# A change to a kernel

A Trainium2 kernel in raw Bass. Each change is traced through the code before it is run; then its result is given, and at the end why.

## The inputs

From the reference program:

~~~python
D_MODEL = 1024
BATCH = 1
SEQ = 256
DEPTH = 2
CTX_LEN = 256
GRID_W = 64
MLA_HEADS = 4
QK_NOPE = 64
QK_ROPE = 32
V_DIM = 64
Q_LORA = 256
KV_LORA = 128
ATTN_W = MLA_HEADS * V_DIM
Q_BLOCK = 128
ROPE_BASE = 10000.0
AXIS_DIM = QK_ROPE // 2
AXIS_FREQS = AXIS_DIM // 2
CONV_W = 256
CONV_K = 31
FOURIER_W = 256
FOURIER_GROUPS = 4
FOURIER_GDIM = FOURIER_W // FOURIER_GROUPS
SGU_W = 256
SGU_GROUPS = 4
SGU_GDIM = SGU_W // SGU_GROUPS
CHUNK = 128
MIX_W = ATTN_W + CONV_W + FOURIER_W + SGU_W
Q_OFF = 0
KV_OFF = Q_OFF + Q_LORA
ROPE_OFF = KV_OFF + KV_LORA
CONV_OFF = ROPE_OFF + QK_ROPE
FOUR_OFF = CONV_OFF + 2 * CONV_W
SGU_OFF = FOUR_OFF + FOURIER_W
GATE_OFF = SGU_OFF + 2 * SGU_W
IN_DIM = GATE_OFF + MIX_W
RMS_EPS = 1e-6
LN_EPS = 1e-5
N_MIX_HEADS = 16
HEAD_DIM = D_MODEL // N_MIX_HEADS
N_HEADS_DIL = 6
DILATED_PAIRS = ((128, 1), (512, 4), (2048, 16))
N_HEADS_DIFF = 4
DIFF_QK_DIM = HEAD_DIM // 2
N_HEADS_SB = 6
D_IN = sum(IN_SIZES)
D_FF = 2816
NORM_EPS = 1e-6
def setup_inputs(seed=0):
    out = dict(first_inputs(seed))
    for name, value in second_inputs(seed + 1).items():
        if name != "x":
            out[name + "_2"] = value
    return out
def setup_inputs(seed=0):
    import zlib
    import numpy as np
    out = dict(_drawn_inputs(seed))
    spreads = {}
    factors = {'ctx': 4.5,
     'b_ada': 3.865,
     'norm_g': 5.325,
     'q_norm_g': 8.0,
     'kv_norm_g': 8.0,
     'conv_b': 8.0,
     'conv_ln_g': 8.0,
     'conv_ln_b': 35.131,
     'b_pw': 25.939,
     'b_fourier': 23.341,
     'sgu_ln_g': 8.0,
     'sgu_ln_b': 8.0,
     'diff_subln_gain_2': 14.577}
    for name, (base, spread) in spreads.items():
        noise = np.random.default_rng([zlib.crc32(name.encode()), seed]).standard_normal(out[name].shape)
        drawn = base * np.exp(spread * noise) if base else spread * noise
        out[name] = __import__('jax').numpy.asarray(drawn.astype(out[name].dtype))
    for name, factor in factors.items():
        out[name] = (out[name] * factor).astype(out[name].dtype)
    return out
~~~

## The kernel

This version passes the check below. Parts that the changes do not touch are left out, as marked.

~~~python
from contextlib import ExitStack
import numpy as np
import concourse.bass as bass
from concourse import mybir
F32 = mybir.dt.float32
F32R = mybir.dt.float32r
ACT = mybir.ActivationFunctionType
ALU = mybir.AluOpType
AXX = mybir.AxisListType.X
P = 128
D = 1024
KD = D // P
T = 256
TT = 512
# ... lines 15 to 17 left out
NOPE = 64
ROPE = 32
QK = NOPE + ROPE
# ... lines 21 to 24 left out
FG_DIM = 64
# ... lines 26 to 50 left out
    def done(self, stage, *key):
        s = self.sem(stage)
        self.counts[stage] = self.counts.get(stage, 0) + 1
        self.table[(stage,) + key] = self.counts[stage]
        return s, 1
    def at(self, stage, *key):
        return self.sem(stage), self.table.get((stage,) + key, 1)
def constants():
# ... lines 59 to 61 left out
    ident = np.eye(P, dtype=f)
# ... lines 63 to 66 left out
    scale = 1.0 / np.sqrt(T * FG_DIM)
# ... lines 68 to 88 left out
    out["k_base"] = np.concatenate([ident, ones, heads2, ntri, -ones, pick, add4, swap4, full, gap, dft_d, dft_n, rope], 1).astype(f)
# ... lines 90 to 106 left out
def projection_banks():
    out = []
    for L in range(2):
        names = [(n, j) for n in "agq" for j in range(2)] + [("kv",), ("kr",)]
        names += [(n, j) for n in "fu" for j in range(2)]
        names += [("v", t) for t in range(4 if L == 0 else 2)] + [("gate", j) for j in range(8)]
        out.append({(n if len(n) > 1 else n[0]): (i + (0 if L else 1)) % 4 for i, n in enumerate(names)})
    return out
PB = projection_banks()
ADA_START = [(0, s) for s in (0, 4, 2, 6)]
ADA_LATER = [(0, 8), (0, 10)] + [(1, s) for s in range(0, 8, 2)]
ADA_NEXT = [(1, 8), (1, 10)]
ADA_PAIRS = ADA_START + ADA_LATER + ADA_NEXT
# ... lines 120 to 126 stand in the diff
             ((10, 12), "qk", (7, 9)), ((13, 14), "v", (3, 4)), ((15, 18), "qk", (10, 13)), ((16, 19), "qk", (11, 14)), ((17, 20), "qk", (12, 15)), ((21, 22), "v", (5, 6))]
PROJ2, PB2 = [], {}
for s, (_, kind, blocks) in enumerate(MIX_SLOTS):
    if kind == "qk":
        PROJ2 += [(2 * s + q, kind, (b,), (0, 1)) for q, b in enumerate(blocks)]
# ... lines 132 to 139 left out
def program(nc, I, out, table):
    ctx = ExitStack()
    with ctx:
# ... lines 143 to 145 left out
        done, at = M.done, M.at
# ... lines 147 to 151 left out
        X = sb("residual", [P, 2, D])
        KB = sb("const_base", [P, C_FIRST])
        vec = sb("vectors", [P, 3, P])
        vT = sb("vectors_T", [P, 3, P])
        ada = sb("ada", [P, 2, 24, 2])
        adag = sb("ada_gain", [P, KD, 2])
        stat = sb("stat", [P, 64])
        eps = sb("eps", [P, 4])
        gain_row = sb("gain_row", [P, D])
        ytmp = sb("scaled_out", [P, 2, 512])
# ... lines 162 to 171 left out
        hT, hL = twins("hT", [P, KD, TT], "hT_low", [P, KD, TT], first)
# ... lines 173 to 175 left out
        GB = gate_row[:, :, :]
# ... lines 177 to 234 left out
        ident, ones = KB[:, C_ID:C_ID + P], KB[:, C_ONES:C_ONES + P]
# ... lines 236 to 242 left out
        B = [ctx.enter_context(nc.psum_tensor(f"bank{i}", [P, 512], F32)) for i in range(8)]
# ... lines 244 to 247 left out
        def XN(t):
            return xn_blocks[:, (t + 1) % 4, :]
        def x_half(L, t, hf):
            return at("x_added", L, t, hf) if (t, hf) in ADDED[L] else at("x_updated", "b1", L, t, hf)
        def xt(t):
            return X[:, t, :] if t < 2 else XC[:, t - 2, :]
# ... lines 254 to 258 left out
        def add(name, items):
# ... lines 260 to 270 left out
        for L in range(2):
# ... lines 272 to 307 left out
        for L in range(2):
# ... lines 309 to 357 left out
        def _(sp):
# ... lines 359 to 372 left out
            sp.dma_start(KB[:, 0:P], I["k_base"][:, 0:P]).then_inc(M.sem("vec_loaded"), 16)
            sp.dma_start(KB[:, C_PICK:C_FULL], I["k_base"][:, C_PICK:C_FULL]).then_inc(M.sem("vec_loaded"), 16)
            n_first = base[("ffn", 0)]
            for n in range(n_first):
                fill(n, *SLOTS[n])
                if n == WIN[0, 0]:
                    sp.dma_start(KB[:, P:C_PICK], I["k_base"][:, P:C_PICK]).then_inc(M.sem("ones_loaded"), 16)
# ... lines 380 to 401 left out
            for t in range(2):
                for hf in range(2):
                    sp.wait_ge(*at("x_new", 5, t, hf))
                    cut = slice(hf * 512, (hf + 1) * 512)
                    sp.dma_start(out[0].rearrange("(t p) d -> t p d", p=P)[t][:, cut], X[:, t, cut]).then_inc(M.sem("stored"), 16)
# ... lines 407 to 409 left out
        def _(pool):
# ... lines 411 to 431 left out
            def layer(L):
# ... lines 433 to 440 left out
                for t in range(nq // P):
# ... lines 442 to 444 left out
                    pool.tensor_tensor(VN[:, t, :], VN[:, t, :], sgu_row[:, 1, :], ALU.add).then_inc(*done("v_affine", "ready", L, t))
# ... lines 446 to 459 left out
                for t in range(nq // P):
                    for n in range(2):
                        if (t, n) in ADDED[L]:
                            continue
                        pool.wait_ge(*at("out_scaled", "b1", L, t, n))
                        x = xt(t)[:, n * 512:(n + 1) * 512]
                        pool.tensor_tensor(x, x, ytmp[:, n, :], ALU.add).then_inc(*done("x_updated", "b1", L, t, n))
# ... lines 467 to 489 left out
        def _(act):
            A = act.activation
            for t in range(2):
                act.dma_start(X[:, t, :], I["x"][0].rearrange("(t p) d -> t p d", p=P)[t]).then_inc(M.sem("x_loaded"), 16)
# ... lines 494 to 512 left out
            def gate_copy(L, v, hf):
                act.wait_ge(*at("gate_rows", L, v, hf))
                A(GB[:, v, hf * 512:(hf + 1) * 512], B[GATE_BANK[L][v, hf]][:, :], ACT.Copy).then_inc(*done("gate_row_ready", L, v, hf))
            def norm(site, tiles):
                for t in tiles:
                    if site == ("b1", 0):
                        A(XN(t), xt(t), ACT.Square, accum_out=stat[:, t:t + 1]).then_inc(*done("sum_squares", *site, t))
                        act.wait_ge(*at("sum_squares", *site, t))
                        A(stat[:, 8 + t:9 + t], stat[:, t:t + 1], ACT.Sqrt, bias=eps[:, 0:1], scale=1.0 / D).then_inc(*done("rms_ready", *site, t))
                        continue
                    for hf in range(2):
                        act.wait_ge(*x_half(0, t, hf))
                        A(krot, xt(t)[:, hf * 512:(hf + 1) * 512], ACT.Square, accum_out=stat[:, 2 * t + hf:2 * t + hf + 1]).then_inc(*done("sum_squares", *site, t, hf))
                        act.wait_ge(*at("sum_squares", *site, t, hf))
                        if hf == 0:
# ... lines 528 to 541 stand in the diff
                        split_high(1)
                    act.wait_ge(*at("x_T", "b1", L, c))
                    act.wait_ge(*at("ada_ready", L, c // 4))
                    A(hT[:, c, 0:T], B[XB[L][c]][:, 0:T], ACT.Identity, scale=adag[:, c, 0:1], bias=ada[:, L, c, 0:1])
                    A(hT[:, c, T:TT], B[XB[L][c]][:, T:TT], ACT.Identity, scale=adag[:, c, 1:2], bias=ada[:, L, c, 1:2]).then_inc(*done("hT_ready_act", "b1", L, c))
                    if L == 0:
                        act.wait_ge(*at("hT_ready_act", "b1", 0, c))
                        A(hH[:, c, :], hT[:, c, :], ACT.Copy).then_inc(*done("first_high", "input", c))
                        act.wait_ge(*at("hT_ready_dve", "b1", 0, c + 1))
                        A(hH[:, c + 1, :], hT[:, c + 1, :], ACT.Copy).then_inc(*done("first_high", "input", c + 1))
# ... lines 552 to 554 left out
                for j in range(2):
                    act.wait_ge(*at("proj", L, "a", j))
                    if L:
                        act.wait_ge(*at("conv_tap", L - 1, j, CONV_K - 1))
                    else:
                        act.wait_ge(*at("set_up"))
                    src = B[PB[L]["a", j]][:, 0:nq].rearrange("p (s n) -> p s n", n=T)
# ... lines 562 to 567 stand in the diff
                    if L == 0 and j == 0:
                        split_high(6)
                if L:
                    ada_copy(*ADA_NEXT[0])
# ... lines 572 to 577 left out
                act.wait_ge(*at("proj", L, "kv"))
                A(kvp, B[PB[L]["kv"]][:, :], ACT.Copy)
                A(sq[:, 2, :], B[PB[L]["kv"]][:, :], ACT.Square).then_inc(*done("kv_part_ready", L))
# ... lines 581 to 589 left out
                A(rq[:, 0, 0:nq], B[4][:, 0:nq], ACT.Sqrt, bias=eps[:, 2:3], scale=float(QK) / 256).then_inc(*done("q_root", L))
                act.wait_ge(*at("kv_square_sum", L))
                A(rq[:, 1, :], B[5][:, :], ACT.Sqrt, bias=eps[:, 0:1], scale=1.0 / 128).then_inc(*done("kv_root", L))
# ... lines 593 to 621 left out
                A(stat[:, 40:40 + nq // P], stat[:, 33:33 + 2 * (nq // P):2], ACT.Sqrt, bias=eps[:, 1:2]).then_inc(*done("v_root", L))
                act.wait_ge(*at("conv_var", L))
                act.wait_ge(*at("q_latent", L, 1))
                A(rq[:, 0, 0:nq], B[5][:, 0:nq], ACT.Sqrt, bias=eps[:, 1:2], scale=1.0 / 256).then_inc(*done("conv_root", L))
                gate_silu(3)
                gate_silu(4)
                for q in range(2):
                    act.wait_ge(*at("conv_normalised", L, q))
                    A(csg[:, q, 0:nq], cacc[:, q, 0:nq], ACT.Silu, scale=vT[:, L, R_CLG + q:R_CLG + q + 1], bias=vT[:, L, R_CLB + q:R_CLB + q + 1]).then_inc(*done("conv_act", L, q))
# ... lines 631 to 650 left out
                def weights(i):
                    seg, h, par = UNITS[i] + (i % 2,)
                    keys = TT if seg == 0 else T
                    for qt in range(2):
                        act.wait_ge(*at("neg_max", L, seg, h, qt))
                        A(Pm[par][:, qt, 0:keys], B[qt][:, 0:keys], ACT.Exp, bias=stat[:, 16 + 2 * par + qt:17 + 2 * par + qt], accum_out=stat[:, 20 + 2 * par + qt:21 + 2 * par + qt]).then_inc(*done("exp_ready", L, seg, h, qt))
# ... lines 657 to 676 left out
                if L == 0:
                    for v, hf in ((0, 1), (1, 0), (1, 1)):
                        gate_copy(0, v, hf)
                    split_high(23)
                    branch_high(0)
# ... lines 682 to 687 stand in the diff
                    act.wait_ge(s_used, step(U - SPLIT + 1, j, 6))
                A(unit_in(WH, U), unit_source(U), ACT.Copy).then_inc(s_high, 1)
            layer(0)
            layer(1)
            A(stat[:, 60:61], eps[:, 0:1], ACT.Sqrt)
# ... lines 693 to 695 left out
            for t in range(2):
                for hf in range(2):
                    cut = slice(hf * 512, (hf + 1) * 512)
                    act.wait_ge(*x_half(1, t, hf))
                    A(XN2[:, t, cut], X[:, t, cut], ACT.Square, accum_out=stat[:, 2 * t + hf:2 * t + hf + 1]).then_inc(*done("final_squares", t, hf))
                    if hf == 0:
                        act.wait_ge(*at("final_squares", t, 0))
                        A(stat[:, 28 + t:29 + t], stat[:, 2 * t:2 * t + 1], ACT.Identity, bias=eps[:, 0:1], scale=1.0 / D).then_inc(*done("final_squares", t, "scaled"))
                act.wait_ge(*at("final_squares", t, 1))
                A(stat[:, 8 + t:9 + t], stat[:, 2 * t + 1:2 * t + 2], ACT.Sqrt, bias=stat[:, 28 + t:29 + t], scale=1.0 / D).then_inc(*done("final_root", t))
            def x_square(i, t, hf):
                act.wait_ge(*(at("x_new", i - 1, t, hf) if i else at("final_scaled", t, hf)))
                A(XN2[:, t, hf * 512:(hf + 1) * 512], X[:, t, hf * 512:(hf + 1) * 512], ACT.Square, accum_out=stat[:, 2 * t + hf:2 * t + hf + 1]).then_inc(*done("sum_squares", "site", i, t, hf))
            def site_norm(i):
                for hf in range(2):
                    x_square(i, 0, hf)
                for c in range(KD):
                    act.wait_ge(*at("x_T", "site", i, c if c < 4 else 4 + c % 2))
# ... lines 714 to 716 left out
                    A(HH[:, c, :], B[X_BANK[c]][:, half * T:(half + 1) * T], ACT.Copy, scale=vT[:, 2, R_PRE + 8 * i + c:R_PRE + 8 * i + c + 1]).then_inc(*done("input_high", i, c))
# ... lines 718 to 720 left out
                A(stat[:, 8:10], stat[:, 6:8], ACT.Sqrt).then_inc(*done("rms_ready", "site", i))
# ... lines 722 to 727 left out
            def site_tail(i):
                for t in range(2):
# ... lines 730 to 732 left out
                    for hf in range(2):
                        act.wait_ge(*y_out(i, t, hf))
                        A(unread, B[4 + 2 * t + hf][:, :], ACT.Square, accum_out=stat[:, 32 + 2 * t + hf:33 + 2 * t + hf]).then_inc(*done("y_squares", i, t, hf))
                        if hf == 0:
                            act.wait_ge(*at("y_squares", i, t, 0))
                            A(stat[:, 36 + t:37 + t], stat[:, 32 + 2 * t:33 + 2 * t], ACT.Identity, bias=e, scale=by).then_inc(*done("y_squares", i, t, "scaled"))
                    act.wait_ge(*at("y_squares", i, t, 1))
                    A(stat[:, 38 + t:39 + t], stat[:, 33 + 2 * t:34 + 2 * t], ACT.Sqrt, bias=stat[:, 36 + t:37 + t], scale=by).then_inc(*done("y_root", i, t))
# ... lines 741 to 791 left out
            def mix(i, n):
# ... lines 793 to 809 left out
                def fractions(*heads):
# ... lines 811 to 813 left out
                    for h in heads:
                        act.wait_ge(*at("z_part", "abs", n, h))
                        A(ZE[:, h, :], ZE[:, h, :], ACT.Exp, scale=-1.0).then_inc(*done("z_part", "exp", n, h))
# ... lines 817 to 845 left out
                for h in range(N_SB):
                    act.wait_ge(*at("z_part", "exp", n, h))
                    A(ZE[:, h, :], ZE[:, h, :], ACT.Ln, bias=1.0).then_inc(*done("z_part", "ln", n, h))
                projected(22, 24)
                act.wait_ge(*at("ob_part", "copied", n))
                A(unread, unread, ACT.Sqrt, bias=eps[:, 0:1]).then_inc(*done("ob_part", "root", n))
# ... lines 852 to 857 left out
                A(stat[:, 60:61], eps[:, 0:1], ACT.Sqrt)
                for U in range(u0 + 32, u0 + 32 + EARLY):
                    high(U)
            for i, (kind, n) in enumerate(SITES):
# ... lines 862 to 869 left out
        def _(dve):
            TS, STT, TTn, CP = dve.tensor_scalar, dve.scalar_tensor_tensor, dve.tensor_tensor, dve.tensor_copy
            dve.wait_ge(*at("vec_transposed"))
            CP(vT[:, :, :], B[0][:, 0:384].rearrange("p (b n) -> p b n", b=3)).then_inc(*done("vec_T", 0))
            def scale_rows(site, tiles):
                for t in tiles:
                    dve.wait_ge(*at("rms_ready", *site, t))
# ... lines 877 to 883 stand in the diff
                TTn(ada[:, m, b0:b1, :], B[7][:, c:c + 2 * (b1 - b0)].rearrange("p (b v) -> p b v", v=2), vT[:, m, b0:b1].unsqueeze(2).to_broadcast([P, b1 - b0, 2]), ALU.add).then_inc(*done(stage, m))
            def modulation(L, half):
                ab, lo = "p (a b) v -> p a b v", 4 * half
                if L == 0:
                    dve.wait_ge(*at("ada_T", *ADA_START[1 + 2 * half]))
                elif half == 0:
# ... lines 890 to 892 left out
                bias = vT[:, L, 0:16].rearrange("p (a b) -> p a b", a=2)[:, :, lo:lo + 4].unsqueeze(3).to_broadcast([P, 2, 4, 2])
                TTn(ada[:, L, 0:16, :].rearrange(ab, a=2)[:, :, lo:lo + 4, :], rows, bias, ALU.add).then_inc(*done("ada_biased", L, half))
                dve.wait_ge(*at("ada_biased", L, half))
                STT(adag[:, lo:lo + 4, :], ada[:, L, 8 + lo:12 + lo, :], 1.0, vT[:, L, R_NORM + lo:R_NORM + lo + 4].unsqueeze(2).to_broadcast([P, 4, 2]), ALU.add, ALU.mult).then_inc(*done("ada_ready", L, half))
            def split_low(u):
                dve.wait_ge(*at("first_high", "weight", u))
                TTn(first_low(u), first_raw(u), first_high(u).bitcast(F32), ALU.subtract).then_inc(*done("first_low", "weight", u))
# ... lines 900 to 912 stand in the diff
                    dve.wait_ge(*at("ada_ready", L, c // 4))
                    dve.wait_ge(*at("x_T", "b1", L, c))
                    TS(hT[:, c, 0:T], B[XB[L][c]][:, 0:T], adag[:, c, 0:1], ada[:, L, c, 0:1], ALU.mult, ALU.add)
                    TS(hT[:, c, T:TT], B[XB[L][c]][:, T:TT], adag[:, c, 1:2], ada[:, L, c, 1:2], ALU.mult, ALU.add).then_inc(*done("hT_ready_dve", "b1", L, c))
                    if L == 0 and c == 5:
                        split_low(1)
                    if L == 0:
                        for q in (c - 1, c):
                            dve.wait_ge(*at("first_high", "input", q))
                            dve.wait_ge(*at("hT_ready_act" if q % 2 == 0 else "hT_ready_dve", "b1", 0, q))
                            TTn(hL[:, q, :], hT[:, q, :], hH[:, q, :].bitcast(F32), ALU.subtract).then_inc(*done("first_low", "input", q))
# ... lines 924 to 940 left out
                TTn(krot[NOPE:QK, 0:T], B[6][NOPE:QK, 0:T], rcos, ALU.mult).then_inc(*done("key_rope", "cos", L))
                CP(krot[NOPE:QK, T:TT], B[6][NOPE:QK, T:TT]).then_inc(*done("key_rope", "copied", L))
                TTn(ropet[NOPE:QK, 0:T], B[7][NOPE:QK, 0:T], rsin, ALU.mult).then_inc(*done("key_rope", "sin", L))
                dve.wait_ge(*at("key_rope", "cos", L))
                dve.wait_ge(*at("key_rope", "sin", L))
                TTn(krot[NOPE:QK, 0:T], krot[NOPE:QK, 0:T], ropet[NOPE:QK, 0:T], ALU.add).then_inc(*done("key_rope", "ready", L))
# ... lines 947 to 968 left out
                for j in range(2):
                    dve.wait_ge(*at("conv_tap", L, j, CONV_K - 1))
                    STT(cacc[:, j, 0:nq], B[4][:, 0:nq], -1.0 / 256, cacc[:, j, 0:nq], ALU.mult, ALU.add).then_inc(*done("conv_centred", L, j))
# ... lines 972 to 980 left out
                dve.reciprocal(rq[:, 1, :], rq[:, 1, :]).then_inc(*done("inverse", "kv", L))
                dve.wait_ge(*at("inverse", "kv", L))
# ... lines 983 to 986 left out
                for t in range(nt):
                    dve.wait_ge(*at("v_copied", L, t))
                    TS(VN[:, t, :], VN[:, t, :], stat[:, 32 + 2 * t:33 + 2 * t], stat[:, 40 + t:41 + t], ALU.subtract, ALU.mult).then_inc(*done("v_normalised", L, t))
# ... lines 990 to 997 left out
                for j in range(2):
                    dve.wait_ge(*at("conv_square", L, j))
                    TTn(cacc[:, j, 0:nq], cacc[:, j, 0:nq], rq[:, 0, 0:nq], ALU.mult).then_inc(*done("conv_normalised", L, j))
# ... lines 1001 to 1003 left out
                for m in range(2):
                    dve.wait_ge(*at("fourier_out", L, m))
                    dve.wait_ge(*at("sg_ready", L, 4 + m))
                    STT(SG[:, 4 + m, 0:nq], B[4 + m][:, 0:nq], vT[:, L, R_BF + m:R_BF + m + 1], SG[:, 4 + m, 0:nq], ALU.add, ALU.mult).then_inc(*done("four_branch", L, m))
                for m in range(2):
                    dve.wait_ge(*at("conv_out", L, m))
                    STT(SG[:, 2 + m, 0:nq], B[6 + m][:, 0:nq], vT[:, L, R_BPW + m:R_BPW + m + 1], SG[:, 2 + m, 0:nq], ALU.add, ALU.mult).then_inc(*done("conv_branch", L, m))
                for m in range(2):
                    dve.wait_ge(*at("sgu_mixed", L, m))
                    dve.wait_ge(*at("u_gated", L, m))
                    TTn(SG[:, 6 + m, 0:nq], B[4 + m][:, 0:nq], U[:, m, 0:nq], ALU.mult).then_inc(*done("sgu_branch", L, m))
                for j in range(2):
# ... lines 1016 to 1018 left out
                    part = ropet[NOPE:QK, :].rearrange("p (h n) -> p h n", h=2)
                    TTn(qn, qc, rcos.unsqueeze(1).to_broadcast([ROPE, 2, T]), ALU.mult).then_inc(*done("query_rope", "cos", L, j))
# ... lines 1021 to 1023 left out
                    TTn(part, B[j][NOPE:QK, :].rearrange("p (h n) -> p h n", h=2), rsin.unsqueeze(1).to_broadcast([ROPE, 2, T]), ALU.mult).then_inc(*done("query_rope", "sin", L, j))
                    dve.wait_ge(*at("query_rope", "sin", L, j))
                    dve.wait_ge(*at("query_rope", "cos", L, j))
                    TTn(qn, qn, part, ALU.add).then_inc(*done("query_rope", "ready", L, j))
# ... lines 1028 to 1036 left out
                def row_scale(i):
# ... lines 1038 to 1043 left out
                    for qt in range(2):
                        TS(Pm[par][:, qt, 0:keys], Pm[par][:, qt, 0:keys], stat[:, 24 + 2 * par + qt:25 + 2 * par + qt], None, ALU.mult).then_inc(*done("p_ready", L, seg, h, qt))
                def gated_heads(p):
# ... lines 1047 to 1050 left out
                    TTn(sl, src, sl, ALU.mult).then_inc(*done("attn_ready", L, seg, j))
# ... lines 1052 to 1071 left out
                    for u in range(24, 30):
                        split_low(u)
                if L:
                    for unit in range(EARLY):
# ... lines 1076 to 1096 stand in the diff
                    for j in range(2):
                        accv = cacc[:, j, 0:nseg * T].rearrange("p (s n) -> p s n", n=T)
                        src = CG[:, j, 0:nseg, k:k + T]
                        w = vT[:, L, R_CW + 2 * k + j:R_CW + 2 * k + j + 1]
                        if k == 0:
                            dve.wait_ge(*at("glu_ready", L, j))
                            TS(accv, src, w, vT[:, L, R_CB + j:R_CB + j + 1], ALU.mult, ALU.add).then_inc(*done("conv_tap", L, j, k))
                        else:
                            dve.wait_ge(*at("conv_tap", L, j, k - 1))
                            STT(accv, src, w, accv, ALU.mult, ALU.add).then_inc(*done("conv_tap", L, j, k))
                    yield
            def low(U, j=None):
                dve.wait_ge(s_high, step(U + 1, j, 6))
                TTn(unit_in(WL, U), unit_source(U), unit_in(WH, U).bitcast(F32), ALU.subtract).then_inc(s_low, 1)
# ... lines 1111 to 1113 left out
            for t in range(2):
# ... lines 1115 to 1117 left out
                for hf in range(2):
                    cut = slice(hf * 512, (hf + 1) * 512)
                    STT(X[:, t, cut], X[:, t, cut], stat[:, 12 + t:13 + t], gain_row[:, cut], ALU.mult, ALU.mult).then_inc(*done("final_scaled", t, hf))
            def lambda_sums():
                dve.wait_ge(M.sem("base_loaded"), 64)
                for m in range(2):
                    for q in range(2):
                        last = dve.tensor_tensor_reduce(out=S2[:, m, q * 32:q * 32 + 32], in0=lam_in[:, m, q * 64:q * 64 + 32], in1=lam_in[:, m, q * 64 + 32:q * 64 + 64], scale=1.0, scalar=0.0, op0=ALU.mult, op1=ALU.add, accum_out=lamv[:, m, q:q + 1])
                    last.then_inc(*done("lambda_part", "sums", m))
            def lambdas():
                for m in range(2):
# ... lines 1129 to 1131 left out
                    TS(lamv[:, m, 5:6], vT[:, 2, R_SUB + m:R_SUB + m + 1], 1.0 - init, None, ALU.mult).then_inc(*done("lambda_part", "gain", m))
# ... lines 1133 to 1137 left out
            def inverse(i):
# ... lines 1139 to 1141 left out
                TTn(stat[:, 6:8], stat[:, 0:4:2], stat[:, 1:4:2], ALU.add).then_inc(*done("x_mean", "sum", i))
                dve.wait_ge(*at("x_mean", "sum", i))
                TS(stat[:, 6:8], stat[:, 6:8], 1.0 / D, eps[:, 0:1], ALU.mult, ALU.add).then_inc(*done("x_mean", "ready", i))
                if SITES[i][0] == "ffn":
                    dve.wait_ge(*at("x_mean", "ready", i))
                    TS(stat[:, 10:12], stat[:, 6:8], 4 * RMS_EPS, None, ALU.mult).then_inc(*done("eps_scaled", i))
# ... lines 1148 to 1153 left out
            def site_tail(i):
                def gained(t, hf):
# ... lines 1156 to 1158 left out
                    TTn(XN2[:, t, cut], B[4 + 2 * t + hf][:, :], gain_row[:, cut], ALU.mult).then_inc(*done("y_gained", i, t, hf))
                def update(t):
# ... lines 1161 to 1164 left out
                    for hf in range(2):
                        cut = slice(hf * 512, (hf + 1) * 512)
                        dve.wait_ge(*at("y_gained", i, t, hf))
                        STT(X[:, t, cut], XN2[:, t, cut], sc, X[:, t, cut], ALU.mult, ALU.add).then_inc(*done("x_new", i, t, hf))
# ... lines 1169 to 1172 left out
            def ffn(i, n):
# ... lines 1174 to 1177 left out
                def gate_scaled(par, ready, j=None):
                    dve.wait_ge(s_added, step(ready - n, j, 2))
                    TTn(gsum[:, par, :], gsum[:, par, :], norm_row, ALU.mult).then_inc(s_gate, 1)
# ... lines 1181 to 1186 left out
                def multiplied(par, ready, j=None):
                    dve.wait_ge(s_up, step(ready - n, j, 2))
                    dve.wait_ge(s_silu, step(ready, j, 2))
                    TTn(hbuf[:, par, :], hbuf[:, par, :], sgate[:, par, :], ALU.mult).then_inc(s_h, 1)
# ... lines 1191 to 1193 left out
                def hidden_low(par, ready, to=None):
                    to = par if to is None else to
                    dve.wait_ge(s_hh, ready)
                    TTn(HBL[:, to, :], hbuf[:, par, :], HBH[:, to, :].bitcast(F32), ALU.subtract).then_inc(s_hl, 1)
# ... lines 1198 to 1239 left out
                TTn(gsum[:, 1, :], B[2][:, 0:T], norm_row, ALU.mult).then_inc(s_gate, 1)
# ... lines 1241 to 1243 left out
                TTn(hbuf[:, 1, :], B[3][:, 0:T], sgate[:, 1, :], ALU.mult).then_inc(s_h, 1)
# ... lines 1245 to 1247 left out
            def mix(i, n):
# ... lines 1249 to 1297 left out
                def softplus(h):
                    dve.wait_ge(*at("z_part", "ln", n, h))
                    if h < 4:
                        STT(ZP[:, h, :], B[Z_BANK[h]][:, 0:384], 0.0, ZE[:, h, :], ALU.max, ALU.add).then_inc(*done("softplus_ready", n, h))
                    else:
                        dve.wait_ge(*at("z_positive", n, h))
                        TTn(ZP[:, h, :], ZP[:, h, :], ZE[:, h, :], ALU.add).then_inc(*done("softplus_ready", n, h))
                def log_weight(h):
                    dve.wait_ge(*at("z_less_sum", n, h))
                    STT(ZE[:, h, :], B[h % 4][:, 0:384], 0.0, gap, ALU.min, ALU.add).then_inc(*done("log_weight", n, h))
# ... lines 1308 to 1384 left out
                for h in (4, 5):
                    dve.wait_ge(*at("z_part", "abs", n, h))
                    TS(ZP[:, h, :], B[Z_BANK[h]][:, 0:384], 0.0, None, ALU.max).then_inc(*done("z_positive", n, h))
# ... lines 1388 to 1420 left out
        def _(pe):
            mm, tr = pe.matmul, pe.transpose
            readers = {b: [] for b in range(8)}
            def hand_over(b, *reads):
                old, readers[b] = readers[b], list(reads)
                return old
# ... lines 1427 to 1457 left out
            def three(o, lhs, rhs, start, stop):
                for m, (x, y) in enumerate(((0, 0), (0, 1), (1, 0))):
                    last = mm(o, lhs(x), rhs(y), start=start and m == 0, stop=stop and m == 2, skip_group_check=True)
                return last
            def gate_rows(L, v, hf):
                pe.wait_ge(*at("gates_biased", L))
                for r in hand_over(GATE_BANK[L][v, hf], ("gate_row_ready", L, v, hf)):
                    pe.wait_ge(*at(*r))
                for c in range(4):
                    last = mm(B[GATE_BANK[L][v, hf]][:, c * P:(c + 1) * P], ada[:, L, 16 + 4 * hf + c, v:v + 1].to_broadcast([P, P]), ident, start=True, stop=True)
                last.then_inc(*done("gate_rows", L, v, hf))
            def layer(L):
                nq = TT if L == 0 else T
                nt = nq // P
                def x_transposes(cs):
                    for c in cs:
                        for r in hand_over(XB[L][c], ("hT_ready_act" if c % 2 == 0 else "hT_ready_dve", "b1", L, c)):
                            pe.wait_ge(*at(*r))
                    for t in range(4):
                        pe.wait_ge(*at("x_scaled", "b1", L, t))
                        for c in cs:
# ... lines 1479 to 1487 stand in the diff
                        pe.wait_ge(*at(*r))
                    for g in range(4):
                        last = tr(B[5][:, g * P:(g + 1) * P], w_s[:, g, :], ident)
                    last.then_inc(*done("ws_transposed", L))
                if L == 0:
                    ada_products(*ADA_START[0])
                    ada_half(*ADA_START[1], 0)
                    x_transposes([0, 1])
                    ada_half(*ADA_START[1], 1)
                    ada_transposes(*ADA_START[0])
                    x_transposes([2, 3])
                    ada_transposes(*ADA_START[1])
                    ada_half(*ADA_START[2], 0)
                    x_transposes([4])
# ... lines 1502 to 1504 left out
                    x_transposes([5])
                    ada_half(*ADA_START[3], 1)
                    x_transposes([7])
                    ada_transposes(*ADA_START[3])
                    x_transposes([6])
                    for r in hand_over(2):
# ... lines 1511 to 1518 stand in the diff
                    bank = PB[0][name if j is None else key]
                    for r in hand_over(bank, reader):
                        pe.wait_ge(*at(*r))
                    pe.wait_ge(*at("first_low", "weight", u))
                    w = (first_high(u), first_low(u))
                    for k in range(KD):
                        last = three(B[bank][:, :], lambda x: w[x][:, k, :], lambda y: hs[y][:, k, :], k == 0, k == KD - 1)
                    last.then_inc(*done("proj", 0, *key))
                def first_two():
# ... lines 1528 to 1531 left out
                    for k, j in [(k, j) for ks in (range(0, 4), range(4, 6), range(6, 8)) for j in range(2) for k in ks]:
# ... lines 1533 to 1536 left out
                        last = three(B[PB[0]["a", j]][:, :], lambda x: w[j][x][:, k, :], lambda y: hs[y][:, k, :], k == 0, k == KD - 1)
                        if k == KD - 1:
                            last.then_inc(*done("proj", 0, "a", j))
                def project(name, j, n, lhs, out_rows, ncol, reader, first=False):
                    if L == 0:
                        project_split(name, j, {"g": 2, "q": 4, "kv": 6, "f": 8, "u": 10, "gate": 14}[name] + (j or 0), reader)
                        return
                    key = (name,) if j is None else (name, j)
                    bank = PB[L][name if j is None else key]
                    for r in hand_over(bank, reader):
                        pe.wait_ge(*at(*r))
# ... lines 1548 to 1554 stand in the diff
                def col(n, w, a, m):
                    return lambda k: cols(n, w)[:, k, a:a + m]
                allp = slice(0, P)
                def sq_sums():
# ... lines 1559 to 1569 left out
                def key_rope(n):
# ... lines 1571 to 1573 left out
                    if L == 0:
                        for m in range(2):
                            for k in range(KD):
                                last = mm(b[32 * (k % 4):32 * (k % 4) + 32, :], cols(n, 160)[:, k, P:P + ROPE], hs[m][:, k, :].bitcast(F32), start=(m == 0 and k < 4), stop=(m == 1 and k >= 4), skip_group_check=True)
                    else:
                        for k in range(KD):
                            last = mm(b[32 * (k % 4):32 * (k % 4) + 32, :], cols(n, 160)[:, k, P:P + ROPE], hT[:, k, :], start=(k < 4), stop=(k >= 4), skip_group_check=True)
# ... lines 1581 to 1610 left out
                for name, s, rd in (("a", 0, "a_ready"), ("g", 1, "conv_gate_ready"), ("q", 2, "q_part_ready")):
                    n = WIN[L, s]
                    pe.wait_ge(*filled(n))
                    if L == 0 and s == 0:
                        first_two()
# ... lines 1616 to 1621 stand in the diff
                pe.wait_ge(*filled(n))
                project("kv", None, n, col(n, 160, 0, P), allp, TT, ("kv_part_ready", L))
                key_rope(n)
                if L:
# ... lines 1626 to 1641 left out
                for t in range(nt):
# ... lines 1643 to 1645 left out
                    if L == 0:
                        pe.wait_ge(*at("first_low", "weight", 13))
                        w = (FH[:, 0:2, :].rearrange("p u (k n) -> p k u n", k=KD), ring_low[:, n % RING, :].rearrange("p (k u n) -> p k u n", k=KD, u=2))
                        o = b[:, 0:256].rearrange("p (u n) -> p u n", u=2)
                    for k in range(KD):
                        if L == 0:
                            last = three(o, lambda x: hs[x][:, k, t * P:(t + 1) * P], lambda y: w[y][:, k], k == 0, k == KD - 1)
# ... lines 1653 to 1758 left out
                def transposes(i, qt):
                    seg, h = UNITS[i]
                    bank = 2 + qt if L == 0 else 2
# ... lines 1762 to 1767 left out
                def weighted(p):
                    seg, j = UNITS[2 * p][0], UNITS[2 * p][1] // 2
                    k0, nk = (0, 4) if seg == 0 else (2, 2)
                    bank, c = (4 + j, 0) if L == 0 else (3, j * T)
# ... lines 1772 to 1847 left out
            def site_norm(i):
                def warm(count):
                    for _ in range(count):
                        mm(B[0][:, :], ident, KB[:, 0:512], start=True, stop=True)
# ... lines 1852 to 2136 left out
    for L in range(2):
# ... lines 2138 to 2148 left out
        I = {n: nc.dram_tensor("in_" + n, v.shape, _mybir.dt.from_np(v.dtype), kind="ExternalInput").ap() for n, v in arrays.items()}
# ... lines 2150 to 2157 left out
~~~

## The check

Each version is built for the chip and then run in the instruction-level simulator with its race detector on. The run must end, and the outputs must be finite and agree with the reference within bounds. A version can fail by a data race, a semaphore race, a deadlock, NaN or inf, wrong values, a read of memory that it has not written, or a refusal by the build. The simulator fills memory that was never written with NaN and refuses most reads of bytes that still belong to an earlier tile.

## Change 1, to the kernel above

~~~diff
--- before.py
+++ after.py
@@ -120,7 +120,8 @@
 ADA_BANK = {pair: 5 + i % 2 if pair in ADA_START else 6 for i, pair in enumerate(ADA_PAIRS)}
 ADA_ROW = {pair: i % 2 for i, pair in enumerate(ADA_PAIRS)}
 XB = ((1, 2, 0, 3, 4, 3, 5, 0), (0, 1, 2, 3, 4, 5, 6, 7))
-ADDED = [{(2, 1), (3, 1)}, {(1, 1)}]
+ADDED = [{(0, 1), (1, 1)}, {(1, 1)}]
+XT2 = [[((0, 2), 0), ((1, 3), 1), ((4, 6), 2), ((5, 7), 3)], [((0, 2), 4), ((1, 3), 5), ((4, 6), 7), ((5, 7), 5)]]
 GATE_BANK = [{(0, 0): 6, (0, 1): 7, (1, 0): 6, (1, 1): 7}, {(0, 0): 6, (0, 1): 7}]
 YB = [{(t, h): 2 * t + h for t in range(4) for h in range(2)}, {(t, h): 4 + 2 * t + h for t in range(2) for h in range(2)}]
 MIX_SLOTS = [((2, 3), "qk", (2, 3)), ((0, 1), "qk", (0, 1)), ((4, 5), "qk", (4, 5)), ((6, 7), "v", (0, 1)), ((9, 11), "qk", (6, 8)), ((8, 23), "v", (2, 7)),
@@ -528,14 +529,25 @@
                             A(stat[:, 28 + t:29 + t], stat[:, 2 * t:2 * t + 1], ACT.Identity, bias=eps[:, 0:1], scale=1.0 / D).then_inc(*done("sum_squares", *site, t, "scaled"))
                     act.wait_ge(*at("sum_squares", *site, t, "scaled"))
                     A(stat[:, 8 + t:9 + t], stat[:, 2 * t + 1:2 * t + 2], ACT.Sqrt, bias=stat[:, 28 + t:29 + t], scale=1.0 / D).then_inc(*done("rms_ready", *site, t))
+            def second_input(part, pairs):
+                for q in pairs:
+                    chunks, bank = XT2[part][q]
+                    act.wait_ge(*at("x_T", "b1", 1, part, q))
+                    act.wait_ge(*at("ada_ready", 1, 1))
+                    for n, c in enumerate(chunks):
+                        A(hT[:, c, part * T:(part + 1) * T], B[bank][:, n * T:(n + 1) * T], ACT.Identity, scale=adag[:, c, part:part + 1], bias=ada[:, 1, c, part:part + 1]).then_inc(*done("hT_ready_act", "b1", 1, part, c))
             def layer(L):
                 nq = TT if L == 0 else T
-                norm(("b1", L), range(4))
-                if L == 0:
+                if L == 0:
+                    norm(("b1", 0), range(4))
                     ada_copy(*ADA_START[0])
                     ada_copy(*ADA_START[1])
-                for c in range(0, KD, 2):
-                    if L == 0 and c == 4:
+                else:
+                    norm(("b1", 1), range(2))
+                    second_input(0, (0, 2))
+                    norm(("b1", 1), range(2, 4))
+                for c in range(0, KD, 2) if L == 0 else ():
+                    if c == 4:
                         ada_copy(*ADA_START[2])
                         ada_copy(*ADA_START[3])
                         split_high(0)
@@ -562,6 +574,8 @@
                     A(CG[:, j, 0:nq // T, PAD:PAD + T], src, ACT.Copy).then_inc(*done("a_ready", L, j))
                     if L == 0:
                         split_high(4 + j)
+                if L:
+                    second_input(1, (0, 2))
                 for j in range(2):
                     act.wait_ge(*at("proj", L, "g", j))
                     A(csg[:, j, 0:nq], B[PB[L]["g", j]][:, 0:nq], ACT.Sigmoid).then_inc(*done("conv_gate_ready", L, j))
@@ -682,6 +696,7 @@
                     branch_high(1)
                     for u in range(24, 30):
                         split_high(u)
+                    A(stat[:, 60:61], eps[:, 0:1], ACT.Sqrt)
             def high(U, j=None):
                 act.wait_ge(*at_slot(UNITS2[U][0], j))
                 if U >= SPLIT:
@@ -877,7 +892,7 @@
                     dve.reciprocal(stat[:, 12 + t:13 + t], stat[:, 8 + t:9 + t]).then_inc(*done("inverse", "rms", *site, t))
                     dve.wait_ge(*at("inverse", "rms", *site, t))
                     if site == ("b1", 1):
-                        dve.wait_ge(*at("y_ready", "b1", 0, 3 if t == 3 else 2, 1))
+                        dve.wait_ge(*(at("y_ready", "b1", 0, 3, 1) if t == 3 else at("wout_used", 0, 3, 0)))
                     TS(XN(t), xt(t), stat[:, 12 + t:13 + t], None, ALU.mult).then_inc(*done("x_scaled", *site, t))
             def biased(m, b0, b1, stage):
                 c = 64 * m + 2 * b0
@@ -900,13 +915,37 @@
             def branch_low(b):
                 dve.wait_ge(*at("first_high", "branch", b))
                 TTn(SGL[:, b, :], SG[:, b, :], SGH[:, b, :].bitcast(F32), ALU.subtract).then_inc(*done("first_low", "branch", b))
+            def out_scaled(L, t, hf):
+                dve.wait_ge(*at("y_ready", "b1", L, t, hf))
+                dve.wait_ge(*at("gate_row_ready", L, t // 2, hf))
+                if t:
+                    dve.wait_ge(*x_half(L, t - 1, hf))
+                elif L:
+                    dve.wait_ge(*x_half(0, 3, hf))
+                TTn(ytmp[:, hf, :], B[YB[L][t, hf]][:, :], GB[:, t // 2, hf * 512:(hf + 1) * 512], ALU.mult).then_inc(*done("out_scaled", "b1", L, t, hf))
+                if (t, hf) in ADDED[L]:
+                    x = xt(t)[:, hf * 512:(hf + 1) * 512]
+                    dve.wait_ge(*at("out_scaled", "b1", L, t, hf))
+                    TTn(x, x, ytmp[:, hf, :], ALU.add).then_inc(*done("x_added", L, t, hf))
+            def second_input(part, pairs):
+                for q in pairs:
+                    chunks, bank = XT2[part][q]
+                    dve.wait_ge(*at("x_T", "b1", 1, part, q))
+                    dve.wait_ge(*at("ada_ready", 1, 1))
+                    for n, c in enumerate(chunks):
+                        TS(hT[:, c, part * T:(part + 1) * T], B[bank][:, n * T:(n + 1) * T], adag[:, c, part:part + 1], ada[:, 1, c, part:part + 1], ALU.mult, ALU.add).then_inc(*done("hT_ready_dve", "b1", 1, part, c))
             def layer(L):
                 nq = TT if L == 0 else T
                 nt = nq // P
                 if L == 0:
                     scale_rows(("b1", 0), range(4))
                     modulation(0, 0)
-                for c in range(1, KD, 2):
+                else:
+                    second_input(0, (1, 3))
+                    out_scaled(0, 3, 1)
+                    scale_rows(("b1", 1), range(2, 4))
+                    second_input(1, (1, 3))
+                for c in range(1, KD, 2) if L == 0 else ():
                     if L == 0 and c == 5:
                         modulation(0, 1)
                         split_low(0)
@@ -1076,21 +1115,10 @@
                         low(unit)
                 for t in range(nt):
                     for hf in range(2):
-                        dve.wait_ge(*at("y_ready", "b1", L, t, hf))
-                        dve.wait_ge(*at("gate_row_ready", L, t // 2, hf))
-                        if t:
-                            dve.wait_ge(*x_half(L, t - 1, hf))
-                        elif L:
-                            dve.wait_ge(*x_half(0, 3, hf))
-                        TTn(ytmp[:, hf, :], B[YB[L][t, hf]][:, :], GB[:, t // 2, hf * 512:(hf + 1) * 512], ALU.mult).then_inc(*done("out_scaled", "b1", L, t, hf))
-                        if (t, hf) in ADDED[L]:
-                            x = xt(t)[:, hf * 512:(hf + 1) * 512]
-                            dve.wait_ge(*at("out_scaled", "b1", L, t, hf))
-                            TTn(x, x, ytmp[:, hf, :], ALU.add).then_inc(*done("x_added", L, t, hf))
-                    if L == 0 and t == 2:
-                        scale_rows(("b1", 1), range(1))
-                if L == 0:
-                    scale_rows(("b1", 1), range(1, 4))
+                        if (L, t, hf) != (0, 3, 1):
+                            out_scaled(L, t, hf)
+                        if L == 0 and (t, hf) in ((1, 1), (2, 0)):
+                            scale_rows(("b1", 1), [hf ^ 1])
             def conv_steps(L):
                 nseg = 2 if L == 0 else 1
                 for k in range(CONV_K):
@@ -1479,9 +1507,22 @@
                             last = tr(B[XB[L][c]][:, t * P:(t + 1) * P], XN(t)[:, c * P:(c + 1) * P], ident)
                             if t == 3:
                                 last.then_inc(*done("x_T", "b1", L, c))
+                def second_transposes(part, pairs):
+                    for q in pairs:
+                        chunks, bank = XT2[part][q]
+                        for r in hand_over(bank, ("hT_ready_act" if q % 2 == 0 else "hT_ready_dve", "b1", 1, part, chunks[1])):
+                            pe.wait_ge(*at(*r))
+                    for t in range(2):
+                        pe.wait_ge(*at("x_scaled", "b1", 1, 2 * part + t))
+                        for q in pairs:
+                            chunks, bank = XT2[part][q]
+                            for n, c in enumerate(chunks):
+                                last = tr(B[bank][:, n * T + t * P:n * T + (t + 1) * P], XN(2 * part + t)[:, c * P:(c + 1) * P], ident)
+                            if t:
+                                last.then_inc(*done("x_T", "b1", 1, part, q))
                 def warm(count):
                     for _ in range(count):
-                        mm(B[2][:, :], ident, X[:, 0, 0:512], start=True, stop=True)
+                        mm(B[0 if L else 2][:, :], ident, KB[:, 0:512] if L else X[:, 0, 0:512], start=True, stop=True)
                 def spatial_transposes():
                     pe.wait_ge(M.sem("small_loaded"), SW * (L + 1))
                     for r in hand_over(5, ("wsT_ready", L)):
@@ -1511,8 +1552,10 @@
                         pe.wait_ge(*at(*r))
                     warm(2)
                 else:
-                    x_transposes(range(6))
-                    x_transposes(range(6, KD))
+                    for r in hand_over(0):
+                        pe.wait_ge(*at(*r))
+                    warm(2)
+                    second_transposes(0, range(4))
                 hs = (hH, hL)
                 def project_split(name, j, u, reader):
                     key = (name,) if j is None else (name, j)
@@ -1548,7 +1591,9 @@
                     b = B[bank]
                     for k in range(KD):
                         if first:
-                            pe.wait_ge(*at("hT_ready_act" if k % 2 == 0 else "hT_ready_dve", "b1", L, k))
+                            pe.wait_ge(*at("hT_ready_act" if k % 2 == 0 else "hT_ready_dve", "b1", 1, 0, k))
+                        if name == "kv" and k in (6, 7):
+                            pe.wait_ge(*at("hT_ready_act" if k == 6 else "hT_ready_dve", "b1", 1, 1, k))
                         last = mm(b[out_rows, 0:ncol], lhs(k), hT[:, k, 0:ncol], start=(k == 0), stop=(k == KD - 1))
                     last.then_inc(*done("proj", L, *key))
                     return last
@@ -1616,6 +1661,8 @@
                         continue
                     for j in range(2):
                         project(name, j, n, col(n, 256, j * P, P), allp, nq, (rd, L, j), (name, j) == ("a", 0))
+                        if L and name == "g":
+                            second_transposes(1, (0, 1, 2) if j == 0 else (3,))
                     if L:
                         ada_half(*ADA_NEXT[s // 2], s % 2)
                 n = WIN[L, 3]
~~~

### Trace

**Step 1. Hunks in order.**
- Constants: `ADDED[0]` becomes `{(0,1),(1,1)}`. `XT2` puts part 0 in banks 0,1,2,3 and part 1 in banks 4,5,7,5.
- ACT: `second_input` is new. Layer 1 norms tiles 0-1, writes part 0 of `hT`, then norms 2-3.
- ACT: `second_input(1, (0, 2))` goes after the `a` copies.
- ACT: a Sqrt into `stat[:, 60:61]` ends layer 0.
- DVE: `scale_rows` for `("b1", 1)` waits on `wout_used` 0,3,0 for t below 3.
- DVE: `out_scaled` becomes a function and `second_input` is new. (0,3,1) moves into layer 1, with the rows of tiles 2-3 after it.
- DVE: the output loop scales row 0 after (1,1) and row 1 after (2,0).
- PE: `second_transposes` is new, and `warm` in layer 1 uses B[0] and KB.
- PE: layer 1 starts with `second_transposes(0, range(4))`.
- PE: `project` waits on the new `hT_ready` keys.
- PE: part 1 transposes follow g0 (q 0,1,2) and g1 (q 3).

**Step 2. ADDED and ytmp.** Pool skips `ADDED[0]`, so it now updates (2,1) and (3,1), and DVE adds (0,1) and (1,1). `out_scaled(0,1,1)` waits on `x_half(0,0,1)`, which is `x_added`. `out_scaled(0,2,1)` waits on `x_added` 0,1,1, and `out_scaled(0,3,1)` on `x_updated` 0,2,1. In layer 1, t=0, `x_half(0,3,1)` is Pool's update. Each half of `ytmp` is reused only after its consumer.

**Step 3. Does the early row scaling close a cycle?** DVE stops after (1,1) on `rms_ready` for tile 0. ACT needs x halves (0,0) and (0,1), both fed already, and the end of its layer 0, which holds gate copies and splits that y needs anyway. For `wout_used` 0,3,0, tile 3 of y is in banks 6 and 7, whose last readers are `gate_row_ready`, so it needs no later `out_scaled`. Row 1 then needs (1,0) from Pool and (1,1) from DVE, both issued. The increment of `wout_used` and the memory under `xn_blocks` are in lines left out; nothing printed contradicts the wait.

**Step 4. Start of layer 1.** PE empties bank 0 through `hand_over(0)`, then warms from `KB[:, 0:512]`. Ident, ones, heads2 and ntri would fill that at 128 columns each, and `site_norm` reads the same span; the widths are left out. The transposes write `n*256 + t*128`, so columns 0-511 of one bank. Banks 0-3 were last read by `out_scaled` of tiles 0 and 1, as `YB[0]` gives. ACT drains q 0 and 2 (chunks 0,2,4,6), DVE q 1 and 3 (1,3,5,7). The reader key is `chunks[1]`, the later of each pair on one engine, so it covers the bank.

**Step 5. Cycle through the delayed (3,1)?** DVE `second_input(0, ...)` needs `x_T` part 0, which needs `x_scaled` 0 and 1 from DVE's layer 0. After it `out_scaled(0,3,1)` frees Pool's last update. ACT `norm(range(2, 4))` needs that update, and stands after ACT's own part 0 work. DVE's scaling of rows 2 and 3 needs ACT's roots. The chain goes forward only.

**Step 6. Projection a and g.** In `PB[1]`, a0=1, a1=2, g0=3, g1=0, q0=1, q1=2, kv=3, kr=0. a0 waits on DVE chunk 3, a1 on ACT chunk 6, g0 on DVE chunk 7, g1 on ACT chunk 2, all of part 0. `ncol` is 256, so only columns 0-255 of `hT` are read, and a0 waits for every k of part 0. After g0, q 0,1,2 take banks 4, 5 and 7, whose old readers are `out_scaled` 0,2,0, 0,2,1 and 0,3,1. After g1, q 3 takes bank 5 again and waits for `hT_ready_dve` 1,1,3. ACT's `second_input(1, ...)` comes after `a_ready` and needs no g result. No hang here.

**Step 7. Who orders part 1 of `hT` before kv?** `project("kv", ..., TT, ...)` reads `hT[:, k, 0:512]`, columns 256-511 included. The added wait is `if name == "kv" and k in (6, 7)`, issued just before those matmuls. k = 0 to 5 run first, without it. Each chunk needs its own source of order:
- k=0,2,4 (ACT): kv takes bank 3, and `hand_over` waits for `conv_gate_ready` 1,0, an ACT instruction issued after `second_input(1, (0, 2))`. The Trainium skill's PSUM page calls ScalarE and VectorE queues strict FIFO, and the kernel itself relies on one increment for two ACT writes. Taken as covered.
- k=1,3 (DVE): the q=3 transposes waited for `hT_ready_dve` 1,1,3, which follows chunk 1. Covered.
- k=5 (DVE): written in q=3 with chunks `(5, 7)`, after `x_T` 1,1,3, which PE signals only after g1.

**Step 8. Is chunk 5 ordered by something else?** PE issues after the q=3 transposes: `ada_half(ADA_NEXT[0], 1)`, q0 (bank 1, `a_ready`), q1 (bank 2, `a_ready`), `ada_half(ADA_NEXT[1], 0)` in bank 6, `filled(n)`, and the kv hand-over of bank 3. The named readers are ACT events. On ACT, the printed g loop waits only for `proj`, then comes `ada_copy(*ADA_NEXT[0])`; none is shown to wait for DVE's chunk 5 or 7. Bank 5, whose reader is DVE chunk 7, is not handed over in those printed lines. The body of `ada_half` is left out, but its work is bank 6 and weights. Thus the k=5 matmul reads `hT[:, 5, 256:512]` while DVE's `TS` into the same bytes has no semaphore path to it. The wait at k=7 comes two matmuls too late.

**Step 9. Would values show it?** Between the q=3 transposes and kv stand 16 q matmuls and at least one `ada_half`, while DVE has only two 256-column reads of bank 5. In time the write probably lands first, so numbers may well be right. The missing order stays, and a detector that follows semaphores reports it.

**Step 10. Remaining places.** `key_rope` reads all of `hT` after the k=6 and k=7 waits, so it is safe. `stat[:, 60:61]` is scratch on ACT. In layer 1 `gate_copy` writes only v=0, while the late `out_scaled(0,3,1)` reads v=1. New operands are PSUM-to-SBUF on ACT and DVE with one PSUM input, legal. Each new stage key is incremented by one engine, in order. Left-out waits on the old `("b1", 1, c)` keys would fall back to 1; none is printed.

**Step 11. Forecast.** The fault met first is the unordered read of chunk 5, part 1 of `hT` by the kv projection against DVE's write. It exists on every schedule as a missing edge, though timing hides it. No deadlock or illegal operand was found. What could save the version is an unseen wait inside `ada_half` or a detector that judges by time only.

Verdict before the run: it fails with a data race (chance of passing: 30 in 100).

### Result

The version failed with a data race.

~~~text
RaceCondition: Single-core race (core 0)
READ(hT) without proper synchronization with prior op WRITE(hT) which is DVE instruction #250, but this READ is only synchronized with DVE instructions through #249.
Prior Instruction I-3023 : DVE TensorScalarPtr wait:S[ada_ready]>=4 out=[dt.float32@hT_set+2816:[[4096, 128], [1, 256]]] in=[dt.float32@bank5_set:[[512, 128], [1, 256]], dt.float32@ada_gain_set+11:[[16, 128], [1, 1]], dt.float32@ada_set+59:[[96, 128], [1, 1]]] op0=AluOpType.mult reverse0=False op1=AluOpType.add reverse1=False apply_transpose=False is_tensor_scalar_addr=False is_scalar_tensor_tensor=False is_tensor_tensor_scan=False negate_second_output=False  update:S[hT_ready_dve]++1
Current Instruction I-6709 :  PE Matmult out=[dt.float32@bank2_set:[[512, 128], [1, 512]]] in=[dt.float32@hT_set+2560:[[4096, 128], [1, 512]], dt.float32@weight_ring_set+4896:[[6144, 128], [1, 128]]] start_tensor_calc=False stop_tensor_calc=False tile_size=(128, 128) tile_position=(0, 0) 
~~~

## Trying a fix

Step 8 found this: I-3023, DVE #250, writes part 1 of chunk 5 (`hT_set+2816` = 5·512+256); kv matmul I-6709 reads 512 columns from +2560, ordered only through #249. Bank 2 corrects step 6: `PB[1]` gives kv 6 % 4. The k=5 matmul needs its own wait.

~~~diff
--- before.py
+++ after.py
@@ -1593,5 +1593,5 @@
                         if first:
                             pe.wait_ge(*at("hT_ready_act" if k % 2 == 0 else "hT_ready_dve", "b1", 1, 0, k))
-                        if name == "kv" and k in (6, 7):
+                        if name == "kv" and k in (5, 6, 7):
                             pe.wait_ge(*at("hT_ready_act" if k == 6 else "hT_ready_dve", "b1", 1, 1, k))
                         last = mm(b[out_rows, 0:ncol], lhs(k), hT[:, k, 0:ncol], start=(k == 0), stop=(k == KD - 1))
~~~

At k=5 the existing expression now selects `hT_ready_dve` 1,1,5, signalled by the racing write itself. DVE needs no kv result to reach that write, so no cycle arises, and chunk 7's later increment follows on the same engine. `key_rope` starts after all three waits. The remaining risk is a second fault beyond this read, likely in memory that left-out lines place, such as the storage of `xn_blocks`, whose rows 2 and 3 are now read later. Chance of passing: 77 in 100.

The patched version passed the check.

The run confirms that the k = 5 read was the fault and that no other fault stops the check; the patched version was not run on a chip. The added wait cures the fault with the semaphore that the write itself raises. The patch keeps every hunk of the change, and the early matmuls of kv still start without it. The forecast's worry about the storage of `xn_blocks` was a guess at left-out lines, and the check found no fault there.

## Why change 1 failed

Before the change, `if first:` made projection a0 wait for every chunk with both halves written; the change waits there for part 0 only. The rule, a semaphore between a producer and a consumer on different engines, rests on the Trainium skill's overview page, which calls unsynchronised concurrent access to the same memory a real hazard. A chip has no such order either; stale data would need DVE to fall behind 16 q matmuls, which was not run.

The trace in hindsight. The forecast before the run was right. Steps 7 and 8 decided it: kv's k = 5 read against DVE's unawaited write.

Step 6 is false in "In `PB[1]`, a0=1, a1=2, g0=3, g1=0, q0=1, q1=2, kv=3, kr=0". The offset is 0 for L = 1, giving 0, 1, 2, 3, 0, 1, 2, 3. Its "a0 waits on DVE chunk 3, a1 on ACT chunk 6, g0 on DVE chunk 7, g1 on ACT chunk 2" should be ACT 2, DVE 3, ACT 6, DVE 7. Step 7's "kv takes bank 3" should be bank 2; the event `conv_gate_ready` 1,0 stands. Step 8's "q0 (bank 1, `a_ready`), q1 (bank 2, `a_ready`)" should be banks 0 and 1, and its "the kv hand-over of bank 3" should be of bank 2.

Steps 3, 4 and 8 leaned on left-out lines. The failing run settles that no unseen wait orders chunk 5, and that likely safe timing does not excuse it. The patched version passed, so the check found no second fault.

To carry over. When a tile's fill is split into parts that are signalled separately, be it by counts of one semaphore as here or by several, list for each consumer of a later part, chunk by chunk, which wait covers that chunk's last write. A wait placed at a later k does not protect an earlier k.
